# A change to a kernel

A Trainium2 kernel in raw Bass. Each change is traced through the code before it is run; then its result is given, and at the end why.

## The inputs

From the reference program:

~~~python
D_MODEL = 1024
BATCH = 1
SEQ = 512
DEPTH = 1
RWKV_HEADS = 8
RWKV_HEAD = 64
RWKV_W = RWKV_HEADS * RWKV_HEAD
DIFF_HEADS = 4
DIFF_QK = 64
DIFF_V = 2 * DIFF_QK
DIFF_W = DIFF_HEADS * DIFF_V
MIX_W = RWKV_W + DIFF_W
DECAY_LORA = 64
ICLR_LORA = 64
GATE_LORA = 160
RWKV_COLS = [RWKV_W, RWKV_W, RWKV_W, DECAY_LORA, ICLR_LORA, GATE_LORA]
SHIFT_COLS = sum(RWKV_COLS)
DIFF_COLS = [DIFF_HEADS * 2 * DIFF_QK, DIFF_HEADS * 2 * DIFF_QK, DIFF_W]
PROJ_W = SHIFT_COLS + sum(DIFF_COLS)
D_FF = 2816
FFN_RES = 0.5
Q_BLOCK = 128
NORM_EPS = 1e-6
GN_EPS = 64e-5
SUBLN_EPS = 1e-5
_first_inputs = first_inputs
_narrow_inputs = first_inputs
GRID_W = 64
CTX_LEN = 256
D_CONV = 1024
CONV_WIDTH = 31
N_HEADS = 8
QK_NOPE = 128
QK_ROPE = 64
V_DIM = 128
Q_LORA = 384
KV_LORA = 256
ROPE_THETA = 10000.0
ATTN_SCALE = (QK_NOPE + QK_ROPE) ** -0.5
D_FF_2 = ((8 * D_MODEL // 3 + 255) // 256) * 256
EPS = 1e-6
_OFF_Q = 2 * D_CONV
_OFF_KV = _OFF_Q + Q_LORA
_OFF_KR = _OFF_KV + KV_LORA
def setup_inputs(seed=0):
    out = dict(first_inputs(seed))
    for name, value in second_inputs(seed + 1).items():
        if name != "x":
            out[name + "_2"] = value
    for name, value in third_inputs(seed + 2).items():
        if name != "x":
            out[name + "_3"] = value
    return out
def setup_inputs(seed=0):
    import zlib
    import numpy as np
    out = dict(_drawn_inputs(seed))
    spreads = {}
    factors = {'g_q_2': 3.362,
     'g_kv_2': 3.874,
     'ln1_g_3': 2.697,
     'p_3': 5.81,
     'ln1_b_3': 6.504,
     'ple_gate_w_3': 8.0,
     'ple_proj_w_3': 5.798}
    for name, (base, spread) in spreads.items():
        noise = np.random.default_rng([zlib.crc32(name.encode()), seed]).standard_normal(out[name].shape)
        drawn = base * np.exp(spread * noise) if base else spread * noise
        out[name] = __import__('jax').numpy.asarray(drawn.astype(out[name].dtype))
    for name, factor in factors.items():
        out[name] = (out[name] * factor).astype(out[name].dtype)
    return out
~~~

## The kernel

This version passes the check below. Parts that the changes do not touch are left out, as marked.

~~~python
import itertools
from contextlib import ExitStack, contextmanager
import concourse.bass as bass
from concourse import mybir
F32 = mybir.dt.float32
F32R = mybir.dt.float32r
ALU = mybir.AluOpType
ACT = mybir.ActivationFunctionType
AX = mybir.AxisListType
P = 128
SEQ = 512
TT = SEQ // P
CTX = 256
KEYS = CTX + SEQ
D = 1024
DT = D // P
RAW = 3
SPLIT = 3
# ... lines 19 to 77 left out
def macro(nc, first=None, counted=True):
    first = first or MACRO_SETS[_uses[1] % 2]
    _uses[1] += counted
    m = Macro()
    with ExitStack() as ctx:
        used = [0]
        def sem(name):
            s = ctx.enter_context(nc.semaphore(f"{name}_{used[0]}", first + used[0]))
            used[0] += 1
            assert first + used[0] <= (MACRO_SETS + SEM_SETS)[1 + (first >= 150)]
            return s
        m.sem = sem
        with nc.Block() as block:
            m.block = block
            yield m
        nc.gpsimd.sem_clear(range(first, first + used[0]))
# ... lines 94 to 97 left out
def col(k, name, i=0):
    c = VEC[name] + i
    return k.vecs[:, c:c + 1]
def mat(k, name):
    return k.mats[:, MAT[name], :]
# ... lines 103 to 106 left out
def keep_busy(k, pe, bank, n, cols=slice(0, SEQ)):
    moving = k.mats[:, 0:4, :].rearrange("p m n -> p (m n)")
    for _ in range(n):
        pe.matmul(k.ps[:, bank, cols], mat(k, "ones"), moving[:, cols], start=True, stop=True)
# ... lines 111 to 122 left out
def next_hi(k, act, c):
    act.wait_ge(k.chunk_done, c + 1)
    make_hi(k, act, c + SPLIT)
def next_lo(k, dve, c):
    make_lo(k, dve, c + SPLIT)
# ... lines 128 to 133 left out
    g0 = k.chunk
# ... lines 135 to 192 left out
        def at(eng, j, b, S):
            if b % per == per - 1:
                fl = b // per
                evac(eng, j * tiles + fl, j * (tiles // 2) + fl // 2, fl % banks, S)
# ... lines 197 to 202 left out
    def __init__(self, k, ctx, n, h, banks, evac_act, evac_dve, first=104):
        self.k, self.n, self.h, self.banks = k, n, h, banks
        self.evac_act, self.evac_dve = evac_act, evac_dve
        self.g0, self.at = k.chunk, 0
# ... lines 207 to 258 left out
def norm(k, src, nt, n, width, eps, gain, dst, shift=None, center=False, scale_x=None):
# ... lines 260 to 262 left out
    with ExitStack() as ctx:
# ... lines 264 to 268 left out
        mean, total = k.ps[:, 0, 0:n], k.ps[:, 1, 0:n]
# ... lines 270 to 380 left out
class Feed:
    chunks = 2
    def __init__(self, k, m, x, gain, h, sq, tmp, rs, bank):
        self.k, self.x, self.gain, self.h, self.sq, self.tmp, self.rs = k, x, gain, h, sq, tmp, rs
        self.bank = bank
        self.hi, self.lo, self.sq_ready = m.sem("feed_hi"), m.sem("feed_lo"), m.sem("feed_sq_ready")
        self.sq_used, self.logged, self.rs_ready = m.sem("feed_sq_used"), m.sem("feed_log"), m.sem("feed_rs")
# ... lines 388 to 397 left out
        act.activation(self.rs, self.tmp, ACT.Exp, scale=-0.5).then_inc(self.rs_ready, 1)
# ... lines 399 to 409 left out
    def pe_square(self, pe, t):
        pe.wait_ge(self.sq_ready, t + 1)
        pe.matmul(self.k.ps[:, self.bank, :], mat(self.k, "ones"), self.sq[:, t % 2, :], start=t == 0,
                  stop=t == DT - 1).then_inc(self.sq_used, 1)
# ... lines 414 to 426 left out
class HalfFeed:
    chunks = 3
    def __init__(self, k, m, x, gain, h, squares, tmp, rs, bank):
        self.k, self.x, self.gain, self.h, self.squares, self.tmp, self.rs = k, x, gain, h, squares, tmp, rs
        self.bank = bank
        self.hi, self.lo, self.sq_ready = m.sem("half_hi"), m.sem("half_lo"), m.sem("half_sq_ready")
        self.pooled, self.added, self.total = m.sem("half_pooled"), m.sem("half_added"), m.sem("half_total")
        self.logged, self.rs_ready = m.sem("half_log"), m.sem("half_rs")
# ... lines 435 to 437 left out
    def act_square(self, act, t):
        act.activation(self.squares[:, t, :], self.x[:, t, :], ACT.Square).then_inc(self.sq_ready, 1)
# ... lines 440 to 447 left out
        act.activation(self.rs, self.tmp, ACT.Exp, scale=-0.5).then_inc(self.rs_ready, 1)
# ... lines 449 to 474 left out
    def pe_lead(self, pe, g0, outs, between=None):
# ... lines 476 to 498 left out
class Factor:
    def __init__(self, k, m, x, sq, tmp, rs, bank, eps=1e-6):
        self.k, self.x, self.sq, self.tmp, self.rs, self.bank, self.eps = k, x, sq, tmp, rs, bank, eps
        self.sq_ready, self.sq_used = m.sem("factor_sq_ready"), m.sem("factor_sq_used")
        self.logged, self.rs_ready = m.sem("factor_log"), m.sem("factor_rs")
# ... lines 504 to 507 left out
    def act_factor(self, act):
        act.wait_ge(self.sq_used, DT)
        act.activation(self.tmp, self.k.ps[:, self.bank, :], ACT.Ln, bias=self.k.eps[self.eps], scale=1.0 / D)\
           .then_inc(self.logged, 1)
        act.wait_ge(self.logged, 1)
        act.activation(self.rs, self.tmp, ACT.Exp, scale=-0.5).then_inc(self.rs_ready, 1)
    pe_square = Feed.pe_square
# ... lines 515 to 538 left out
        self.g0 = k.chunk
# ... lines 540 to 576 left out
        k, rs = self.k, self.feed.rs
# ... lines 578 to 634 left out
class Normed:
# ... lines 636 to 641 left out
        self.g0 = k.chunk
        k.chunk += DT * self.per
        self.y_done, self.acc_done, self.sum_done = m.sem("y_done"), m.sem("acc_done"), m.sem("sum_done")
        self.logged, self.a_ready, self.scaled = m.sem("y_log"), m.sem("a_ready"), m.sem("y_scaled")
# ... lines 646 to 678 left out
    def act(self, act):
        k = self.k
        last = DT * self.per - 1
# ... lines 682 to 703 left out
        act.activation(self.a, self.tmp, ACT.Exp, scale=-0.5).then_inc(self.a_ready, 1)
# ... lines 705 to 734 left out
class HalfNormed(Normed):
# ... lines 736 to 815 left out
    def act_factor(self, act, s):
        k, cols = self.k, HALVES[s]
        act.wait_ge(self.sum_done, s + 1)
        act.activation(self.tmp[:, cols], k.ps[:, self.bank, cols], ACT.Ln, bias=k.eps[1e-6], scale=1.0 / D)\
           .then_inc(self.logged, 1)
        act.wait_ge(self.logged, s + 1)
        act.activation(self.a[:, cols], self.tmp[:, cols], ACT.Exp, scale=-0.5).then_inc(self.a_ready, 1)
# ... lines 823 to 899 left out
        self.g0 = k.chunk
# ... lines 901 to 935 left out
        k, rs = self.k, self.feed.rs
# ... lines 937 to 1002 left out
        self.at = 0
# ... lines 1004 to 1060 left out
                dve.tensor_tensor(k.ps[:, 4:6, w - P:w], k.ps[:, 4:6, w - P:w], bcast_mid(mat(k, "after"), 2), ALU.add)\
# ... lines 1062 to 1103 left out
def rwkv_prepare(k, rw, v_tok, sig, iclr, kk, sq, th, lora, pc, w65, i65, p65, q65, one65, lora_d, bg):
# ... lines 1105 to 1111 left out
    with ExitStack() as ctx:
# ... lines 1113 to 1153 left out
        def _(act):
# ... lines 1155 to 1159 left out
            for n in range(8):
                act.wait_ge(up_done, n + 1)
                act.activation((sig if n < 4 else iclr)[:, n % 4, :], k.ps[:, up_bank(n), :], ACT.Sigmoid,
                               bias=col(k, "w0" if n < 4 else "a0", n % 4)).then_inc(sig_ready, 1)
# ... lines 1164 to 1239 left out
        self.k, self.at, self.xt, self.at_ready, self.parts = k, at, xt, at_ready, parts
# ... lines 1241 to 1318 left out
def rwkv_matrices_and_inverses(k, rw, a_t, b_t, v_tok, tri, arb, rv, y, xt, tmp, diff):
# ... lines 1320 to 1322 left out
    last = len(jobs)
# ... lines 1324 to 1417 left out
    with macro(nc, first=104, counted=False) as m:
# ... lines 1419 to 1651 left out
def at(k, name, kb, shape, dtype=F32):
    return k.nc.alloc_sbuf_tensor_at(k.name(name), shape, dtype, offset=k.arena + int(kb * 1024))
# ... lines 1654 to 1657 left out
    acc, a, rs = (at(k, n, kb + o, [P, SEQ]) for n, o in (("acc", 12), ("a", 14), ("rs", 16)))
# ... lines 1659 to 1662 left out
    sg, up, sq, acc, a, rs = block_rings(k, 126)
# ... lines 1664 to 1752 left out
def second_feed_forward(k, x, rw, yd, modx, modc, gains):
    nc = k.nc
    gain = lambda name: (lambda t: col(k, name, t))
    sg, up, sq, acc, a, rs = block_rings(k)
# ... lines 1757 to 1759 left out
    with macro(nc) as m:
# ... lines 1761 to 1771 left out
        factor = Factor(k, m, x, sq, acc, rs, 4)
# ... lines 1773 to 1822 left out
        rs = first_feed_forward(k, x, vecs, mats, x_t, rw, hm)
# ... lines 1824 to 1833 left out
        rs = second_feed_forward(k, x, rw, yd, modx, modc, gains)
# ... lines 1835 to 1856 left out
    for i, (m, scale, g) in enumerate(((modx, 8, "g_mix"), (modc, 8, "g_mix"), (modx, 32, "g_ffn"))):
# ... lines 1858 to 1861 left out
        self.k, self.x, self.gain, self.shift, self.rs, self.val, self.h = k, x, gain, shift, rs, val, h
# ... lines 1863 to 1887 left out
        g0 = k.chunk
# ... lines 1889 to 2006 left out
        g0 = k.chunk
# ... lines 2008 to 2389 left out
def merge_branches(k, x, u, gates, modx, rs, x_saved):
# ... lines 2391 to 2393 left out
    total, mean = at(k, "conv_total", 17, [P, SEQ]), at(k, "conv_mean", 19, [P, SEQ])
    sq, rs_c, tmp = at(k, "conv_sq", 22, [P, 4, SEQ]), at(k, "conv_factor", 30, [P, SEQ]), at(k, "conv_log", 32, [P, SEQ])
    mid = [u[:, t, HALO:HALO + SEQ] for t in range(DT)]
    with macro(k.nc) as m:
        copies = Copies(k, m, [x[:, t, :] for t in range(DT)], oh)
        factor = Factor(k, m, x, sq, tmp[:, :], rs, 5)
# ... lines 2400 to 2404 left out
        g0 = k.chunk
# ... lines 2406 to 2415 left out
        def _(pe):
# ... lines 2417 to 2434 left out
            def chunk(i, h):
# ... lines 2436 to 2560 left out
def gated_feed_forward(k, x, modx, gain, rs, pool_in):
# ... lines 2562 to 2564 left out
    mean, rs3 = at(k, "mean", 140, [P, SEQ]), at(k, "ln_factor", 142, [P, SEQ])
    with macro(k.nc) as m:
# ... lines 2567 to 2577 left out
        g0 = k.chunk
# ... lines 2579 to 2589 left out
        def _(pe):
# ... lines 2591 to 2625 left out
            pe.matmul(k.ps[:, 6, :], mat(k, "ones"), acc, start=True, stop=True).then_inc(mean_done, 1)
            pe.wait_ge(sq_added, DT - 1)
            pe.matmul(k.ps[:, 5, :], mat(k, "ones"), rs, start=True, stop=True).then_inc(power_done, 1)
# ... lines 2629 to 2632 left out
            for i in range(2, 4):
# ... lines 2634 to 2637 left out
                mm.then_inc(k.chunk_done, 1)
            keep_busy(k, pe, 4, 3)
        @m.block.scalar
        def _(act):
# ... lines 2642 to 2653 left out
            for i in range(3 * DT):
# ... lines 2655 to 2657 left out
                if i % 3 == 2:
                    f = i // 3
                    act.wait_ge(x_out, f + 1)
                    if f >= 2:
                        act.wait_ge(sq_added, max(1, f - 2))
                    act.activation(sq[:, f % 2, :], x[:, f, :], ACT.Square).then_inc(sq_ready, 1)
            act.wait_ge(mean_done, 1)
            act.activation(mean[:, :], k.ps[:, 6, :], ACT.Copy, scale=1.0 / D).then_inc(mean_ready, 1)
            for t in range(DT):
                act.wait_ge(centred, t + 1)
                if t == 0:
                    act.wait_ge(sq_added, DT - 1)
                spread.act_tile(act, t)
            act.wait_ge(var_ready, 1)
            act.activation(rs3[:, :], rs3[:, :], ACT.Ln).then_inc(logged, 1)
            act.wait_ge(logged, 1)
            act.activation(rs3[:, :], rs3[:, :], ACT.Exp, scale=-0.5).then_inc(spread.rs_ready, 1)
# ... lines 2675 to 2680 left out
        def _(dve):
# ... lines 2682 to 2685 left out
            def square_add(f):
                dve.wait_ge(sq_ready, f + 1)
                if f == 1:
                    dve.tensor_tensor(rs, sq[:, 0, :], sq[:, 1, :], ALU.add).then_inc(sq_added, 1)
                else:
                    dve.wait_ge(sq_added, f - 1)
                    dve.tensor_tensor(rs, rs, sq[:, f % 2, :], ALU.add).then_inc(sq_added, 1)
# ... lines 2693 to 2711 left out
            for i in range(3 * DT):
                next_lo(k, dve, gd + i)
                if i % 3 == 2:
                    f = i // 3
                    dve.scalar_tensor_tensor(x[:, f, :], k.ps[:, f % 4, :], modx[:, 40 + f:41 + f], x[:, f, :],
                                             ALU.mult, ALU.add).then_inc(x_out, 1)
                    dve.wait_ge(x_out, f + 1)
# ... lines 2719 to 2727 left out
            dve.wait_ge(mean_ready, 1)
            for t in range(DT):
                dve.scalar_tensor_tensor(x[:, t, :], x[:, t, :], g_final(t), mean[:, :], ALU.mult, ALU.subtract)\
                   .then_inc(centred, 1)
            dve.wait_ge(power_done, 1)
            dve.tensor_scalar(a, k.ps[:, 5, :], 1e-5 / D, 1e-11, ALU.mult, ALU.add).then_inc(floor_ready, 1)
            dve.wait_ge(floor_ready, 1)
            dve.wait_ge(spread.sq_used, DT)
            dve.scalar_tensor_tensor(rs3[:, :], k.ps[:, 7, :], 1.0 / D, a, ALU.mult, ALU.add).then_inc(var_ready, 1)
            dve.wait_ge(spread.rs_ready, 1)
            dve.wait_ge(centred, DT)
# ... lines 2739 to 2746 left out
def norm_tiles(k, tiles, gain, scale, eps, ones="ones", bg=Idle(), slices=0, place=None):
    n_tiles = len(tiles)
    assert n_tiles % 4 == 0
    with ExitStack() as ctx:
        sb = lambda n: ctx.enter_context(k.nc.sbuf_tensor(k.name(n), [P, 4, SEQ], F32))
        sq, lg, rs = place or (sb("sq"), sb("lg"), sb("rs"))
        block, sq_ready, sum_ready, log_ready, rs_ready, done = ctx.enter_context(
# ... lines 2754 to 2759 left out
        def _(pe):
            for n in range(n_tiles):
                pe.wait_ge(sq_ready, n + 1)
# ... lines 2763 to 2769 left out
        def _(act):
            for first in range(0, n_tiles, 4):
                for n in range(first, first + 4):
                    if n >= 4:
                        act.wait_ge(sum_ready, n - 3)
                    act.activation(sq[:, n % 4, :], tiles[n], ACT.Square).then_inc(sq_ready, 1)
                for n in range(first, first + 4):
                    act.wait_ge(sum_ready, n + 1)
                    if n >= 4:
                        act.wait_ge(rs_ready, n - 3)
                    act.activation(lg[:, n % 4, :], k.ps[:, n % 4, :], ACT.Ln, bias=k.eps[eps], scale=scale)\
                       .then_inc(log_ready, 1)
                for n in range(first, first + 4):
# ... lines 2783 to 2785 left out
                    act.activation(rs[:, n % 4, :], lg[:, n % 4, :], ACT.Exp, scale=-0.5)\
                       .then_inc(rs_ready, 1)
                bg.act(act, gaps[first // 4])
        @block.vector
        def _(dve):
            for n in range(n_tiles):
                dve.wait_ge(rs_ready, n + 1)
# ... lines 2793 to 2799 left out
def branches_front(k, h, qkv, pool_in, mix, k_tok, v_tok, beta, nbeta, g, egc, ekg, egl, mix_d, mix_saved):
# ... lines 2801 to 2804 left out
    rs, sig = at(k, "norm_factor", 129.25, [P, 4, SEQ]), at(k, "pool_gate", 129.25, [P, 4, SEQ])
    ba = at(k, "ba", 137.25, [P, SEQ])
    v, e, u1, ln, rc, sp_ = (at(k, n, 117 + 2 * i, [P, SEQ])
# ... lines 2808 to 2812 left out
    pool_chunk, g0 = b0 + 1 + POOL_AT, b0 + 26
# ... lines 2814 to 2821 left out
    with macro(k.nc, 107) as m:
        ba_kept, pre_ready, tap_done, silu_done = (m.sem(n) for n in ("ba_kept", "pre_ready", "tap_done", "silu_done"))
        sq_ready, sum_ready, log_ready, rs_ready, normed = (
            m.sem(n) for n in ("sq_ready", "sum_ready", "log_ready", "rs_ready", "normed"))
# ... lines 2826 to 2828 left out
        (v_ready, abs_ready, e_ready, ln_ready, u_ready, rc_ready, ratio, plus, beta_ready, a_ready, na_ready, g_ready,
         rows_turned, kept, summed) = (m.sem(n) for n in (
             "v_ready", "abs_ready", "e_ready", "ln_ready", "u_ready", "rc_ready", "ratio", "plus", "beta_ready",
             "a_ready", "na_ready", "g_ready", "rows_turned", "kept", "summed"))
        turned, copied, scaled = (m.sem(n) for n in ("turned", "copied", "scaled"))
# ... lines 2834 to 2840 left out
        def _(gp):
# ... lines 2842 to 2857 left out
            for n in range(2 * DT):
# ... lines 2859 to 2861 left out
                gp.tensor_tensor(chunks(sq[:, n % 2, :]), tile(n), tile(n), ALU.mult).then_inc(sq_ready, 1)
        @m.block.tensor
        def _(pe):
            def chunk(c, bank):
# ... lines 2866 to 2868 left out
                mm.then_inc(k.chunk_done, 1)
            def square_sum(n):
                pe.wait_ge(sq_ready, n + 1)
# ... lines 2872 to 2891 left out
            for f in range(3 * DT):
                if f == POOL_AT:
# ... lines 2894 to 2897 left out
                    for o in range(DT):
# ... lines 2899 to 2902 left out
                        mm.then_inc(pool_done if o < DT - 1 else k.chunk_done, 1)
# ... lines 2904 to 2912 left out
            for i in range(DT):
# ... lines 2914 to 2931 left out
                if i == 4:
# ... lines 2933 to 2940 left out
                    mm.then_inc(summed, 1)
# ... lines 2942 to 2944 left out
        def _(act):
# ... lines 2946 to 2950 left out
            for f in range(3 * DT):
# ... lines 2952 to 2978 left out
                if f >= 8 and f % 4 == 0 and f < 24:
                    for n in range(f - 8, f - 4):
                        act.wait_ge(log_ready, n + 1)
                        act.activation(rs[:, n % 4, :], rs[:, n % 4, :], ACT.Exp, scale=-0.5).then_inc(rs_ready, 1)
            silu(3 * DT - 1)
            act.wait_ge(normed, 2 * DT)
            for i in range(DT):
# ... lines 2986 to 2991 left out
                if i == 1:
                    act.activation(na[r, 0:1], col(k, "a_log")[r, :], ACT.Exp).then_inc(a_ready, 1)
# ... lines 2994 to 2996 left out
                    act.activation(e[r, :], u1[r, :], ACT.Exp, scale=-1.0).then_inc(e_ready, 1)
                    act.wait_ge(u_ready, 1)
                    act.activation(ln[r, :], rc[r, :], ACT.Ln).then_inc(ln_ready, 1)
# ... lines 3000 to 3003 left out
                if i == 5:
                    act.wait_ge(summed, 1)
# ... lines 3006 to 3010 left out
        def _(dve):
            def window(i):
# ... lines 3013 to 3015 left out
                dve.scalar_tensor_tensor(d[:, i, 16:], src[:, pad + 16:], 1.0 / w, u[:, pad + 16:], ALU.mult,
                                         ALU.subtract).then_inc(diff, 1)
# ... lines 3018 to 3020 left out
                dve.tensor_tensor(d[:, i, 0:16], d[:, i, 0:16], u[:, pad:pad + 16], ALU.subtract).then_inc(diff, 1)
            next_lo(k, dve, b0)
            for f in range(3 * DT):
# ... lines 3024 to 3043 left out
                if f >= 9 and f % 4 in (1, 2):
                    first = 4 * ((f - 9) // 4) + 2 * (f % 4 - 1)
                    for n in range(first, first + 2):
                        dve.wait_ge(rs_ready, n + 1)
                        dve.scalar_tensor_tensor(tile(n), tile(n), P ** -0.5 if n < DT else 1.0,
                                                 chunks(rs[:, n % 4, :]), ALU.mult, ALU.mult).then_inc(normed, 1)
            dve.tensor_scalar(v[r, :], ba[r, :], col(k, "dt_bias")[r, :], None, ALU.add).then_inc(v_ready, 1)
            for i in range(DT):
# ... lines 3052 to 3055 left out
                if i == 1:
# ... lines 3057 to 3069 left out
                    dve.tensor_tensor(e[r, :], e[r, :], ln[r, :], ALU.mult).then_inc(ratio, 1)
# ... lines 3071 to 3083 left out
                if i >= 6:
                    dve.wait_ge(kept, 4)
                    dve.wait_ge(copied, DT)
                    for T in range(2 * i - 12, 2 * i - 10):
                        kt = k_tok[:, 2 * T:2 * T + 2, :].rearrange("p c (a n) -> p (c a) n", n=P)
                        dve.tensor_tensor(kt, kt, bcast_last(by_pair(ekg[:, 2 * T:2 * T + 2, :]), P), ALU.mult)\
                           .then_inc(scaled, 1)
def delta_matrices_and_inverses(k, q, key, tmp, nbeta, g, at, attn, xt, inverse_tmp, bg):
# ... lines 3092 to 3100 left out
    with stage(k.nc, *names, *more) as (block, gm_ready, gb_ready, d_ready, cum_ready, decay_ready, eg_ready,
# ... lines 3102 to 3203 left out
        def _(act):
            for n in range(units):
# ... lines 3206 to 3209 left out
                act.activation(dec, k.ps[:, 0, 0:256], ACT.Exp).then_inc(decay_ready, 1)
# ... lines 3211 to 3215 left out
                act.activation(eg, k.ps[:, 1, :], ACT.Exp).then_inc(eg_ready, 1)
# ... lines 3217 to 3260 left out
class Centred:
    def __init__(self, k, m, x, sq, mean, rs, eps):
        self.k, self.x, self.sq, self.mean, self.rs, self.eps = k, x, sq, mean, rs, eps
        self.mean_done, self.mean_ready, self.centred = m.sem("mean_done"), m.sem("mean_ready"), m.sem("centred")
        self.sq_ready, self.sq_used = m.sem("ln_sq_ready"), m.sem("ln_sq_used")
        self.logged, self.rs_ready = m.sem("ln_log"), m.sem("ln_rs")
    def pe_mean(self, pe, t, bank):
        mm = pe.matmul(self.k.ps[:, bank, :], mat(self.k, "ones"), self.x[:, t, :], start=t == 0, stop=t == DT - 1)
        if t == DT - 1:
            mm.then_inc(self.mean_done, 1)
    def pe_square(self, pe, r, t, bank):
        pe.wait_ge(self.sq_ready, DT * r + t + 1)
        pe.matmul(self.k.ps[:, bank, :], mat(self.k, "ones"), self.sq[:, t % 2, :], start=t == 0, stop=t == DT - 1)\
          .then_inc(self.sq_used, 1)
    def act_mean(self, act, r, bank):
        act.wait_ge(self.mean_done, r + 1)
        act.activation(self.mean, self.k.ps[:, bank, :], ACT.Copy, scale=1.0 / D).then_inc(self.mean_ready, 1)
    def act_square(self, act, r, t):
        n = DT * r + t
        act.wait_ge(self.centred, n + 1)
        if n >= 2:
            act.wait_ge(self.sq_used, n - 1)
        act.activation(self.sq[:, t % 2, :], self.x[:, t, :], ACT.Square).then_inc(self.sq_ready, 1)
    def act_factor(self, act, r, bank):
        act.wait_ge(self.sq_used, DT * (r + 1))
        act.activation(self.rs, self.k.ps[:, bank, :], ACT.Ln, bias=self.k.eps[self.eps], scale=1.0 / D)\
           .then_inc(self.logged, 1)
        act.wait_ge(self.logged, r + 1)
        act.activation(self.rs, self.rs, ACT.Exp, scale=-0.5).then_inc(self.rs_ready, 1)
    def dve_centre(self, dve, t):
        dve.tensor_tensor(self.x[:, t, :], self.x[:, t, :], self.mean, ALU.subtract).then_inc(self.centred, 1)
def delta_scan_and_close(k, q, key, k_tok, v_tok, xt, attn, beta, egc, egl, o, gate, h, mix_d, p_d, out, bg, slices):
# ... lines 3293 to 3302 left out
    mean, rs = at(k, "ln_mean", 76, [P, SEQ]), at(k, "ln_factor3", 78, [P, SEQ])
# ... lines 3304 to 3307 left out
    stacked = [(a, b, o) for a in range(4) for b, o in enumerate(both)]
# ... lines 3309 to 3312 left out
    heads = lambda ap: ap.rearrange("p (h n) -> p h n", n=64)
    gaps = bg.gaps(*slices * 8)
    g0 = k.chunk
    gp0 = g0 + DT
    gm = gp0 + 2
    gg = gm + 4 * half
# ... lines 3319 to 3325 stand in the diff
        osq_ready, osum, olog, ors_ready, onormed = (
            m.sem(n) for n in ("o_sq_ready", "o_sum", "o_log", "o_rs_ready", "o_normed"))
        mix_in, gated, merged, o_hi, o_lo = (m.sem(n) for n in ("mix_in", "gated", "merged", "o_hi", "o_lo"))
        half_out, x_out = m.sem("x_half_out"), m.sem("x_out")
        ln = Centred(k, m, x, sq, mean[:, :], rs[:, :], 1e-5)
        feed = Shift(k, m, lambda t: x[:, t, :], lambda t: col(k, "ln1_g", t), lambda t: col(k, "ln1_b", t),
                     rs[:, :], lambda t: x[:, t, :], h)
# ... lines 3333 to 3339 stand in the diff
            else:
                eng.wait_ge(p_done, f - f // 4 + 1)
        @m.block.sync
        def _(sp):
            for j in range(8):
                if j == 6:
                    sp.wait_ge(s_done, 6)
                    sp.dma_start(mixes[0][:, :, :], mix_d[:, 0:6, :]).then_inc(mix_in, 16)
# ... lines 3348 to 3361 stand in the diff
            sp.wait_ge(stored, 16 * DT)
        @m.block.tensor
        def _(pe):
            def head_sum(j):
                pe.wait_ge(osq_ready, j + 1)
                if j:
                    pe.wait_ge(olog, j)
                pe.matmul(o_sum, mat(k, "ones"), osq[:, :], start=True, stop=True).then_inc(osum, 1)
# ... lines 3370 to 3406 left out
            def lead(c, ready, hp, banks):
                pe.wait_ge(k.split_ready, c + 2)
                for t in range(DT):
                    pe.wait_ge(ready, t + 1)
                    for n in range(2):
                        mm = products(k, pe, c + n, k.ps[:, banks[n], :], hp[0][:, t, :], hp[1][:, t, :], t * P,
                                      t == 0, t == DT - 1)
                        if t == DT - 1:
                            mm.then_inc(k.chunk_done, 1)
            def chunk(c, hp, bank):
# ... lines 3417 to 3419 left out
                mm.then_inc(k.chunk_done, 1)
            keep_busy(k, pe, 0, 9)
            lead(g0, o_lo, (oh, ol), (0, 1))
            for i in range(2, DT):
                pe.wait_ge(k.split_ready, g0 + i + 1)
                if i >= 4:
                    pe.wait_ge(x_out, i - 3)
                chunk(g0 + i, (oh, ol), i % 4)
                pe.wait_ge(x_out, i - 1)
                ln.pe_mean(pe, i - 2, 6)
            def p_out(f):
# ... lines 3431 to 3435 left out
                elif f < 6:
                    pe.wait_ge(x_out, f + 3)
# ... lines 3438 to 3442 left out
                mm.then_inc(k.chunk_done if f % 4 == 3 else p_done, 1)
            pe.wait_ge(x_out, 7)
            ln.pe_mean(pe, 6, 6)
            p_out(0)
            pe.wait_ge(x_out, 8)
            ln.pe_mean(pe, 7, 6)
            p_out(1)
            p_out(2)
            for t in range(DT):
                ln.pe_square(pe, 0, t, 7)
# ... lines 3453 to 3456 left out
            for half_no in range(2):
                c = gm + 2 * half * half_no
                first = 0
                if half_no == 0:
                    pe.wait_ge(ln.mean_ready, 1)
                    pe.wait_ge(ln.logged, 1)
                    lead(c, feed.lo, h, ring)
                    first = 2
                for i in range(first, half):
# ... lines 3466 to 3471 left out
                    chunk(c + i, h, ring[n % 4])
                c += half
                for f in range(DT):
                    n = DT * (half_no + 1) + f
                    for b in range(2):
                        pe.wait_ge(k.split_ready, c + 2 * f + b + 1)
                        if b == 0:
                            pe.wait_ge(pp_left, 6)
                            pe.wait_ge(x_out, n - 3)
# ... lines 3481 to 3484 left out
                                          mid[1][:, 8 * b + t, :], t * P, b == 0 and t == 0, b == 1 and t == 7)
                        mm.then_inc(k.chunk_done, 1)
            pe.wait_ge(relu_ready, 2 * half)
            lead(gg, r_lo, h, ring)
            for i in range(2, DT):
                pe.wait_ge(k.split_ready, gg + i + 1)
# ... lines 3491 to 3503 stand in the diff
            for j in range(7):
                if j:
                    gp.wait_ge(s_ready, j)
                    gp.wait_ge(o_done, j)
                else:
# ... lines 3509 to 3514 stand in the diff
                bg.act(act, gap)
                if bg.ended(gap):
                    act.preload_act_table_set("natural_log_exp_and_others")
            def head_factor(j):
                act.wait_ge(osum, j + 1)
                if j:
                    act.wait_ge(onormed, j)
                act.activation(ors[:, :], o_sum, ACT.Ln, bias=k.eps[1e-6], scale=1.0 / P).then_inc(olog, 1)
                act.wait_ge(olog, j + 1)
                act.activation(ors[:, :], ors[:, :], ACT.Exp, scale=-0.5).then_inc(ors_ready, 1)
            act.preload_act_table_set("natural_log_exp_and_others")
            for j in range(8):
# ... lines 3527 to 3531 left out
                act.activation(osq[:, :].rearrange("p (b n) -> p b n", b=2), o_new, ACT.Square).then_inc(osq_ready, 1)
# ... lines 3533 to 3539 left out
            for i in range(DT):
                next_hi(k, act, g0 + i)
# ... lines 3542 to 3548 left out
            ln.act_mean(act, 0, 6)
            keep_p(1)
            for t in range(DT):
                ln.act_square(act, 0, t)
                if t == 3:
                    next_hi(k, act, gp0)
            ln.act_factor(act, 0, 7)
            for t in range(DT):
# ... lines 3557 to 3559 left out
                if t == 5:
                    next_hi(k, act, gp0 + 1)
            for half_no in range(2):
                c = gm + 2 * half * half_no
                for i in range(half):
                    n = half * half_no + i
                    next_hi(k, act, c + i)
                    if n >= 4:
                        act.wait_ge(mid_lo, n - 3)
                    act.activation(relu[:, n % 4, :], k.ps[:, ring[n % 4], :], ACT.Relu).then_inc(relu_ready, 1)
                    act.wait_ge(relu_ready, n + 1)
                    act.activation(relu[:, n % 4, :], relu[:, n % 4, :], ACT.Square).then_inc(relu_sq, 1)
                for i in range(half):
                    next_hi(k, act, c + half + i)
                    if half_no and i % 2:
# ... lines 3575 to 3592 stand in the diff
                dve.wait_ge(ors_ready, j + 1)
                dve.wait_ge(o_kept, j + 1)
                dve.scalar_tensor_tensor(o_at(j), o_at(j), col(k, "o_norm"), heads(ors[:, :]), ALU.mult, ALU.mult)\
                   .then_inc(onormed, 1)
            for j in range(8):
                dve.wait_ge(ks_ready, j + 1)
                dve.tensor_tensor(r0[:, :, :], turned(k.ps[:, 0, :]), bcast_last(egc[:, j, :], P), ALU.mult)\
                   .then_inc(scaled, 1)
                dve.wait_ge(scaled, j + 1)
                dve.tensor_tensor(r0[:, :, :], turned(v_tok[:, j, :]), r0[:, :, :], ALU.subtract)\
# ... lines 3603 to 3630 left out
            for t in range(DT):
# ... lines 3632 to 3634 left out
                dve.tensor_tensor(ol[:, t, :], o[:, t, :], oh[:, t, :].bitcast(F32), ALU.subtract).then_inc(o_lo, 1)
            def residual(n, f, bank):
# ... lines 3637 to 3639 left out
                dve.scalar_tensor_tensor(x[:, f, :], h[1][:, f, :].bitcast(F32), ALPHA, x[:, f, :], ALU.mult,
                                         ALU.add).then_inc(x_out, 1)
            for i in range(DT):
                next_lo(k, dve, g0 + i)
                residual(i, i, i % 4)
                if i == 2:
                    dve.wait_ge(p_hi, 1)
                    dve.tensor_tensor(pl[:, :, :], p[:, :, :], ph[:, :, :].bitcast(F32), ALU.subtract)\
                       .then_inc(p_lo, 1)
            dve.wait_ge(x_out, DT)
            dve.wait_ge(ln.mean_ready, 1)
            for t in range(DT):
                ln.dve_centre(dve, t)
            next_lo(k, dve, gp0)
            dve.wait_ge(ln.rs_ready, 1)
            dve.wait_ge(ln.centred, DT)
            feed.dve_val(dve, 0)
            for t in range(DT):
# ... lines 3658 to 3660 left out
                if t == 5:
                    next_lo(k, dve, gp0 + 1)
            def r_low(f):
                dve.wait_ge(r_hi, f + 1)
                dve.tensor_tensor(h[1][:, f, :], x[:, f, :], h[0][:, f, :].bitcast(F32), ALU.subtract)\
                   .then_inc(r_lo, 1)
            for half_no in range(2):
                c = gm + 2 * half * half_no
                for i in range(half):
                    n = half * half_no + i
                    next_lo(k, dve, c + i)
# ... lines 3672 to 3674 left out
                    dve.tensor_tensor(mid[1][:, i, :], relu[:, n % 4, :], mid[0][:, i, :].bitcast(F32),
                                      ALU.subtract).then_inc(mid_lo, 1)
                for i in range(half):
                    next_lo(k, dve, c + half + i)
# ... lines 3679 to 3681 left out
                    if half_no == 0:
                        residual(DT + f, f, f % 4)
                        continue
                    dve.wait_ge(x_out, DT + f + 1)
                    dve.tensor_tensor(x[:, f, :], x[:, f, :], k.ps[:, f % 4, :], ALU.add).then_inc(x_out, 1)
                    if f:
# ... lines 3688 to 3709 stand in the diff
    with ExitStack() as ctx:
        beta, nbeta, g, egc, ekg = (at(k, n, 144 + i / 8, [P, 8, 4])
                                    for i, n in enumerate(("beta", "nbeta", "g", "egc", "ekg")))
        egl = at(k, "egl", 144.625, [P, 8, 8])
        mix_saved = ctx.enter_context(nc.semaphore("mix_saved", 106))
        def act_evac(act, i, bg):
# ... lines 3716 to 3727 left out
        bg = Background(k, ctx, 16, h, (6, 7), act_evac, dve_evac)
# ... lines 3729 to 3735 left out
        nc.gpsimd.sem_clear(range(104, 107))
# ... lines 3737 to 3742 left out
def bass_three_blocks(nc, wstream, vecs, mats, x_t, lora, g_up, c_rows, wmod, ctx_t, rope_t, p_t, out):
    _uses[0] = _uses[1] = 0
    k = Kit()
    k.nc, k.wstream, k.chunk = nc, wstream, 0
# ... lines 3747 to 3751 left out
    with ExitStack() as ctx:
        sb = lambda n, s, d=F32: ctx.enter_context(nc.sbuf_tensor(n, s, d))
        k.ps = ctx.enter_context(nc.psum_tensor("ps", [P, 8, 512], F32))
        k.raw = sb("raw", [P, RAW, CHUNK])
        k.whi = sb("whi", [P, SPLIT, CHUNK], F32R)
        k.wlo = sb("wlo", [P, SPLIT, CHUNK], F32R)
        k.landed = [ctx.enter_context(nc.semaphore(f"landed{s}", 248 + s)) for s in range(RAW)]
        k.chunk_done, k.hi_ready, k.split_ready = (
            ctx.enter_context(nc.semaphore(n, 252 + i)) for i, n in enumerate(("chunk_done", "w_hi_ready", "w_split")))
# ... lines 3761 to 3763 left out
        k.eps = {e: k.epsb[:, i:i + 1] for i, e in enumerate((1e-6, 64e-5, 1e-5, 10.397207708399179))}
        k.eps["two15"] = k.epsb[:, 3:4]
        k.half = sb("half_gains", [P, 2 * DT])
        k.wmod, k.c_rows, k.mod_x, k.mod_c = wmod, c_rows, sb("mod_x", [P, 48]), sb("mod_c", [P, 16])
        x = sb("x", [P, DT, SEQ])
        k.arena = PERSISTENT
        rs, modx, modc, gains = first_block(k, x, vecs, mats, x_t, lora, g_up)
        h, pool_in = second_block(k, x, rs, modx, modc, gains, ctx_t, rope_t)
        third_block(k, h, pool_in, x, p_t, out)
        with stage(nc, "stream_end") as (block, _):
            @block.sync
            def _(sp):
                last = k.chunk + SPLIT + RAW
                for s in range(RAW):
                    sp.wait_ge(k.landed[s], 16 * len(range(s, last, RAW)))
def _tiles(w):
    import numpy as np
    kk, f = -(-w.shape[0] // P), -(-w.shape[1] // P)
    out = np.zeros((kk * P, f * P), np.float32)
    out[:w.shape[0], :w.shape[1]] = w
    return out.reshape(kk, P, f, P).transpose(0, 2, 1, 3)
def _chunks(tiles):
    import numpy as np
    out = np.zeros((P, 8, P), np.float32)
    for i, t in enumerate(tiles):
# ... lines 3789 to 3809 left out
def _matrices():
# ... lines 3811 to 3813 left out
    m = {
        "ident": i == j, "ones": np.ones((P, P)), "ones64": same,
# ... lines 3816 to 3818 left out
        "count": np.ones((P, 1)) * np.concatenate(
# ... lines 3820 to 3836 left out
def _stream(i, stop):
# ... lines 3838 to 3840 left out
    if stop > 1:
        w = g("w_in")
        rw, df = w[:, :1824], w[:, 1824:]
        s += _dense(np.concatenate([rw[:, 1536:1664], rw[:, 1664:1824],
                                    np.zeros((D, 96), np.float32)], 1))
# ... lines 3846 to 3928 left out
~~~

## The check

Each version is built for the chip and then run in the instruction-level simulator with its race detector on. The run must end, and the outputs must be finite and agree with the reference within bounds. A version can fail by a data race, a semaphore race, a deadlock, NaN or inf, wrong values, a read of memory that it has not written, or a refusal by the build. The simulator fills memory that was never written with NaN and refuses most reads of bytes that still belong to an earlier tile.

## Change 1, to the kernel above

~~~diff
--- before.py
+++ after.py
@@ -3319,7 +3319,17 @@
     k.chunk += DT + 2 + 4 * half + DT
     p_bank = (4, 5, 0, 1, 2, 3, 4, 5)
     ring = (6, 7, 4, 5)
-    with macro(k.nc, 150) as m:
+    shift, seen, summed, square = (at(k, n, 64 + 2 * i, [P, SEQ])[:, :] for i, n in enumerate(
+        ("tail_shift", "tail_seen", "tail_sum", "tail_mean_square")))
+    squares = at(k, "tail_squares", 80, [P, DT, SEQ])
+    tail = ("seen_added", "seen_sum", "shift_ready", "shifted", "front_shifted", "back_shifted", "all_added",
+            "sq_ready", "sq_added", "mean_done", "power_done", "mean_ready", "square_ready", "var_ready", "factor",
+            "centred", "scaled", "pool_centred", "pool_scaled")
+    HEAD, OWN = 4, 5
+    with macro(k.nc, 150) as m, ExitStack() as ctx:
+        (seen_added, seen_sum, shift_ready, shifted, front_shifted, back_shifted, all_added, tail_sq, sq_added,
+         tail_mean, tail_power, mean_ready, square_ready, var_ready, factor, tail_centred, tail_scaled, pool_centred,
+         pool_scaled) = (ctx.enter_context(k.nc.semaphore("tail_" + n, 107 + i)) for i, n in enumerate(tail))
         (zeroed, ks_ready, scaled, r0_ready, u_done, vn_ready, s_done, decayed, s_ready, o_done, o_kept) = (
             m.sem(n) for n in ("zeroed", "ks_ready", "scaled", "r0_ready", "u_done", "vn_ready", "s_done", "decayed",
                                "s_ready", "o_done", "o_kept"))
@@ -3333,7 +3343,8 @@
         p_in, p_hi, p_lo, p_done, pp_left = (m.sem(n) for n in ("p_in", "p_hi", "p_lo", "p_done", "p_left"))
         relu_ready, relu_sq, mid_hi, mid_lo = (m.sem(n) for n in ("relu_ready", "relu_sq", "mid_hi", "mid_lo"))
         r_hi, r_lo, sig_ready, ple_ready = (m.sem(n) for n in ("r_hi", "r_lo", "ple_sigmoid", "ple_product"))
-        last_scaled, last_ready, stored = (m.sem(n) for n in ("last_scaled", "last_ready", "stored"))
+        last_ready, stored = (m.sem(n) for n in ("last_ready", "stored"))
+        leaving = (0, 5, 1, 6, 2, 3, 7, 4)
         def p_produced(eng, f):
             if f % 4 == 3:
                 eng.wait_ge(k.chunk_done, gp0 + f // 4 + 1)
@@ -3348,14 +3359,14 @@
                     sp.wait_ge(r0_ready, 2)
                     sp.dma_start(mixes[1][:, :, :], mix_d[:, 6:8, :]).then_inc(mix_in, 16)
                 bg.sp(sp, gaps[3 * j:3 * j + 3])
-            for c in range(g0, gg + DT):
+            for c in range(g0, gg + DT - SPLIT - RAW):
                 next_load(k, sp, c)
                 if c == g0:
                     sp.wait_ge(onormed, 8)
                     sp.wait_ge(o_done, 8)
                     sp.dma_start(p[:, :, :], p_d.rearrange("p (a n) -> p a n", a=2)).then_inc(p_in, 16)
-            for t in range(DT):
-                sp.wait_ge(last_ready, t + 1)
+            for n, t in enumerate(leaving):
+                sp.wait_ge(last_ready, n + 1)
                 sp.dma_start(out[:, t * SEQ:(t + 1) * SEQ], x[:, t, :]).then_inc(stored, 16)
             sp.wait_ge(p_in, 16)
             sp.wait_ge(mix_in, 32)
@@ -3491,13 +3502,19 @@
                 if i >= 4:
                     pe.wait_ge(sig_ready, i - 3)
                 chunk(gg + i, h, ring[i % 4])
-                pe.wait_ge(x_out, 3 * DT + i - 1)
-                ln.pe_mean(pe, i - 2, 0)
-            for t in range(DT - 2, DT):
-                pe.wait_ge(x_out, 3 * DT + t + 1)
-                ln.pe_mean(pe, t, 0)
-            for t in range(DT):
-                ln.pe_square(pe, 1, t, 1)
+                if i == HEAD:
+                    pe.wait_ge(seen_added, HEAD - 1)
+                    pe.matmul(k.ps[:, 0, :], mat(k, "ones"), seen, start=True, stop=True).then_inc(seen_sum, 1)
+            pe.wait_ge(all_added, DT - 2)
+            pe.matmul(k.ps[:, 1, :], mat(k, "ones"), summed, start=True, stop=False)
+            pe.wait_ge(sq_added, DT - 2)
+            pe.matmul(k.ps[:, 2, :], mat(k, "ones"), squares[:, 0, :], start=True, stop=False)
+            keep_busy(k, pe, 3, 1)
+            pe.wait_ge(x_out, 4 * DT)
+            pe.matmul(k.ps[:, 1, :], mat(k, "ones"), x[:, DT - 1, :], start=False, stop=True).then_inc(tail_mean, 1)
+            pe.wait_ge(tail_sq, DT)
+            pe.matmul(k.ps[:, 2, :], mat(k, "ones"), squares[:, DT - 1, :], start=False, stop=True)\
+              .then_inc(tail_power, 1)
         @m.block.gpsimd
         def _(gp):
             gp.memset(s2[:, 0, :, :], 0.0).then_inc(zeroed, 1)
@@ -3509,6 +3526,29 @@
                     gp.wait_ge(zeroed, 1)
                 gp.tensor_tensor(s2[:, (j + 1) % 2, :, :], s2[:, j % 2, :, :], bcast_last(egl[:, j, :], P),
                                  ALU.mult).then_inc(decayed, 1)
+            for t in range(1, HEAD):
+                gp.wait_ge(x_out, 3 * DT + t + 1)
+                if t > 1:
+                    gp.wait_ge(seen_added, t - 1)
+                gp.tensor_tensor(seen, x[:, 0, :] if t == 1 else seen, x[:, t, :], ALU.add).then_inc(seen_added, 1)
+            gp.wait_ge(shift_ready, 1)
+            for t in (DT - 2, DT - 1):
+                gp.tensor_tensor(x[:, t, :], x[:, t, :], shift, ALU.subtract).then_inc(shifted, 1)
+            for t in range(3, 6):
+                gp.wait_ge(x_out, 3 * DT + t + 1)
+                gp.tensor_tensor(x[:, t, :], x[:, t, :], shift, ALU.subtract).then_inc(back_shifted, 1)
+            for t in range(1, DT - 1):
+                gp.wait_ge(tail_sq, t + 1)
+                if t > 1:
+                    gp.wait_ge(sq_added, t - 1)
+                gp.tensor_tensor(squares[:, 0, :], squares[:, 0, :], squares[:, t, :], ALU.add).then_inc(sq_added, 1)
+            gp.wait_ge(mean_ready, 1)
+            for t in range(OWN, DT):
+                gp.tensor_tensor(x[:, t, :], x[:, t, :], mean[:, :], ALU.subtract).then_inc(pool_centred, 1)
+            gp.wait_ge(factor, 2)
+            for t in range(OWN, DT):
+                gp.wait_ge(pool_centred, t - OWN + 1)
+                gp.tensor_tensor(x[:, t, :], x[:, t, :], rs[:, :], ALU.mult).then_inc(pool_scaled, 1)
         @m.block.scalar
         def _(act):
             def gates(gap):
@@ -3575,18 +3615,36 @@
                         act.wait_ge(x_out, 2 * DT + i // 2 + 1)
                         act.activation(h[0][:, i // 2, :], x[:, i // 2, :], ACT.Copy).then_inc(r_hi, 1)
             for i in range(DT):
-                next_hi(k, act, gg + i)
+                if i < DT - SPLIT:
+                    next_hi(k, act, gg + i)
+                else:
+                    act.wait_ge(k.chunk_done, gg + i + 1)
                 if i >= 4:
                     act.wait_ge(x_out, 3 * DT + i - 3)
                 act.activation(sig[:, i % 4, :], k.ps[:, ring[i % 4], :], ACT.Sigmoid).then_inc(sig_ready, 1)
-            act.preload_act_table_set("natural_log_exp_and_others")
-            ln.act_mean(act, 1, 0)
-            for t in range(DT):
-                ln.act_square(act, 1, t)
-            ln.act_factor(act, 1, 1)
-            for t in range(DT):
-                act.wait_ge(last_scaled, t + 1)
-                act.activation(x[:, t, :], x[:, t, :], ACT.Identity, bias=col(k, "ln2_b", t)).then_inc(last_ready, 1)
+                if i == HEAD:
+                    act.wait_ge(seen_sum, 1)
+                    act.activation(shift, k.ps[:, 0, :], ACT.Copy, scale=1.0 / (HEAD * P)).then_inc(shift_ready, 1)
+                if i == 5:
+                    for t in range(6):
+                        act.wait_ge(front_shifted if t < 3 else back_shifted, t % 3 + 1)
+                        act.activation(squares[:, t, :], x[:, t, :], ACT.Square).then_inc(tail_sq, 1)
+                if i == DT - 1:
+                    act.preload_act_table_set("natural_log_exp_and_others")
+                if i >= 6:
+                    act.wait_ge(x_out, 3 * DT + i + 1)
+                    act.activation(squares[:, i, :], x[:, i, :], ACT.Square).then_inc(tail_sq, 1)
+            act.wait_ge(tail_mean, 1)
+            act.activation(mean[:, :], k.ps[:, 1, :], ACT.Copy, scale=1.0 / D).then_inc(mean_ready, 1)
+            act.activation(square, k.ps[:, 1, :], ACT.Square, scale=1.0 / D).then_inc(square_ready, 1)
+            act.wait_ge(var_ready, 1)
+            act.activation(rs[:, :], square, ACT.Ln, bias=k.eps[1e-5]).then_inc(factor, 1)
+            act.wait_ge(factor, 1)
+            act.activation(rs[:, :], rs[:, :], ACT.Exp, scale=-0.5).then_inc(factor, 1)
+            for t in leaving:
+                act.wait_ge(*((tail_scaled, t + 1) if t < OWN else (pool_scaled, t - OWN + 1)))
+                act.activation(x[:, t, :], x[:, t, :], ACT.Identity, bias=col(k, "ln2_b", t),
+                               scale=col(k, "ln2_g", t)).then_inc(last_ready, 1)
         @m.block.vector
         def _(dve):
             def head_norm(j):
@@ -3688,22 +3746,46 @@
                         r_low(f - 1)
             r_low(DT - 1)
             for i in range(DT):
-                next_lo(k, dve, gg + i)
+                if i < DT - SPLIT:
+                    next_lo(k, dve, gg + i)
                 dve.wait_ge(sig_ready, i + 1)
                 dve.wait_ge(pp_left, i + 1)
                 dve.tensor_tensor(sig[:, i % 4, :], sig[:, i % 4, :], pp[:, i, :], ALU.mult).then_inc(ple_ready, 1)
                 dve.wait_ge(ple_ready, i + 1)
-                dve.wait_ge(x_out, 2 * DT + i + 1)
+                if i < 6:
+                    dve.wait_ge(x_out, 2 * DT + i + 1)
+                else:
+                    dve.wait_ge(shifted, i - 5)
                 dve.tensor_tensor(x[:, i, :], x[:, i, :], sig[:, i % 4, :], ALU.add).then_inc(x_out, 1)
-            dve.wait_ge(x_out, 4 * DT)
-            dve.wait_ge(ln.mean_ready, 2)
-            for t in range(DT):
-                ln.dve_centre(dve, t)
-            dve.wait_ge(ln.rs_ready, 2)
-            dve.wait_ge(ln.centred, 2 * DT)
-            for t in range(DT):
-                dve.scalar_tensor_tensor(x[:, t, :], x[:, t, :], col(k, "ln2_g", t), rs[:, :], ALU.mult, ALU.mult)\
-                   .then_inc(last_scaled, 1)
+                if i == HEAD:
+                    dve.wait_ge(shift_ready, 1)
+                    for t in range(3):
+                        dve.tensor_tensor(x[:, t, :], x[:, t, :], shift, ALU.subtract).then_inc(front_shifted, 1)
+                    dve.wait_ge(front_shifted, 2)
+                    dve.tensor_tensor(summed, x[:, 0, :], x[:, 1, :], ALU.add).then_inc(all_added, 1)
+                    dve.wait_ge(front_shifted, 3)
+                    dve.wait_ge(all_added, 1)
+                    dve.tensor_tensor(summed, summed, x[:, 2, :], ALU.add).then_inc(all_added, 1)
+                for t in {5: (3, 4, 5), 6: (6,)}.get(i, ()):
+                    if t < 6:
+                        dve.wait_ge(back_shifted, t - 2)
+                    else:
+                        dve.wait_ge(x_out, 3 * DT + t + 1)
+                    dve.wait_ge(all_added, t - 1)
+                    dve.tensor_tensor(summed, summed, x[:, t, :], ALU.add).then_inc(all_added, 1)
+            dve.wait_ge(mean_ready, 1)
+            dve.tensor_tensor(x[:, 0, :], x[:, 0, :], mean[:, :], ALU.subtract).then_inc(tail_centred, 1)
+            dve.wait_ge(square_ready, 1)
+            dve.wait_ge(tail_power, 1)
+            dve.scalar_tensor_tensor(square, k.ps[:, 2, :], 1.0 / D, square, ALU.mult, ALU.subtract)\
+               .then_inc(var_ready, 1)
+            for t in range(1, OWN):
+                dve.tensor_tensor(x[:, t, :], x[:, t, :], mean[:, :], ALU.subtract).then_inc(tail_centred, 1)
+            dve.wait_ge(factor, 2)
+            for t in range(OWN):
+                dve.wait_ge(tail_centred, t + 1)
+                dve.tensor_tensor(x[:, t, :], x[:, t, :], rs[:, :], ALU.mult).then_inc(tail_scaled, 1)
+    k.nc.gpsimd.sem_clear(range(107, 107 + len(tail)))
 def deltanet(k, qkv, h, pool_in, gate, mix_d, p_d, out):
     nc = k.nc
     q, key, v = by_chunk(qkv, 0), by_chunk(qkv, 1), qkv[:, 16:24, :]
~~~

### Trace

1. The hunks, in order.
- Set-up: SBUF tiles `shift`, `seen`, `summed`, `square` at 64, 66, 68 and 70 KiB, `squares` at 80 to 96 KiB, and 19 semaphores from 107.
- Semaphore names: `last_scaled` goes and `leaving` appears.
- Sync queue: the load loop ends at `gg + DT - SPLIT - RAW`, and the stores follow `leaving`.
- PE: `seen` goes into bank 0, the sum into bank 1, the squares into bank 2, and a filler into bank 3.
- GpSimd: sums, shifts, square sums, centring and scaling.
- ScalarE: splits stop at `DT - SPLIT`; squares, mean, factor and final affine follow.
- VectorE: splits stop likewise; shifts, `summed`, variance, and tiles 0 to 4 follow. Then comes a clear of 107 to 125.

2. Semaphores. `tail` holds 19 names, so 107 + 18 = 125, below the macro's 150. `mix_saved` is 106, so there is no overlap with it. The clear covers `range(107, 126)` and stands after the macro's block ends. Within the block each new semaphore's increments come from one engine: for example `factor` only from ScalarE and `shifted` only from GpSimd. This closes.

3. Split counts. PE at i waits for `k.split_ready` of `gg + i + 1`. The loops now split at i = 0 to 4, producing chunks `gg+3` to `gg+7`. Chunk `gg+7` is the last one consumed, so nothing is missing. ScalarE at i = 5, 6, 7 waits `k.chunk_done` directly before it reads the bank. This closes.

4. Could the middle of the loop lock up? At i = 4 PE runs its chunk, then waits `seen_added` 3, which needs `x_out` 28, VectorE's i = 3. That needs `sig_ready` 4, already posted. ScalarE at i = 4 posts `sig_ready` 5 and then waits `seen_sum`. VectorE at i = 4 posts `x_out` 29 and waits `shift_ready`. GpSimd shifts tiles 6 and 7, then 3, 4 and 5 at `x_out` 28, 29 and 30. VectorE's i = 5 needs `sig_ready` 6, which ScalarE posts before it enters its six squares. At i = 6 VectorE waits `shifted` 1, already posted. No cycle forms.

5. Could the shift overwrite a tile still being summed? `seen` reads tiles 0 to 3 and posts `seen_added` 3. PE waits for that, ScalarE waits for `seen_sum`, and every shift waits `shift_ready`, or follows on GpSimd after that wait. The reads therefore finish first. Tiles 6 and 7 are shifted before their ple addition, and `dve.wait_ge(shifted, i - 5)` gates that addition, so the result carries the same shift.

6. Sums. `all_added` runs 1, 2, then t = 3 to 6 waiting 2 to 5, ending at 6 = DT - 2. PE waits 6, adds `summed`, then adds `x[:, 7, :]` after `x_out` 32. `sq_added` ends at 6 for t = 1 to 6; PE adds `squares[:, 0, :]` and then `squares[:, 7, :]` after `tail_sq` 8. Each bank has one start and one stop, and bank 3's filler does not touch their written bits, since the Trainium skill's page "PSUM — Partial Sum Buffer" confines the clearing to the bank the matmul writes. Banks 0 to 3 were last read by VectorE for `x_out` up to 24, long before 28.

7. Variance and scaling. `square` holds the squared mean, and VectorE forms the mean of squares minus it after `square_ready` and `tail_power`. ScalarE adds eps in `Ln` and takes `Exp` at `factor` 2. GpSimd touches only SBUF here. Its tiles 5, 6 and 7 and VectorE's 0 to 4 are disjoint, and each final activation waits for its own `pool_scaled` or `tail_scaled`. `last_ready` is counted by n, matching `leaving`. Whose bytes lie at 64 to 72 and 80 to 96 KiB is in left-out declarations, so nothing is claimed about them.

8. The shortened loads. The old loop called `next_load(k, sp, c)` for every c to `gg + DT - 1`; the new one leaves out six, c = `gg+2` to `gg+7`. Does anything still count those DMAs? The body of `next_load` is left out. The printed ring fixes its likely meaning: `next_hi` and `next_lo` split `c + SPLIT`, freeing a raw slot, and the load that follows them is chunk `c + SPLIT + RAW`. The last chunk used is `gg + DT - 1`, which equals `k.chunk - 1`, so the six dropped loads are pure overrun and compute does not need them.

9. Counting their completions. `bass_three_blocks` ends with `last = k.chunk + SPLIT + RAW` and `sp.wait_ge(k.landed[s], 16 * len(range(s, last, RAW)))` for s = 0, 1, 2. The diff changes neither this nor `k.chunk += DT + 2 + 4 * half + DT`. With N for `k.chunk`, the old stream loaded the first 6 and then one per consumed chunk: N + 6, exactly `last`. The new stream loads N.

10. With N = 3q as an example, each slot gets 16·q, while the wait asks 16·(q + 2). For other remainders the shortfall is also two loads per slot, because six consecutive chunks hit each of the three slots twice. Could other increments fill it? The semaphores at 248 to 250 are the stream's own, and no later load is printed after the third block; `stream_end` only waits. Could the old count have had six spare? Its end formula names the prologue depth SPLIT + RAW plus every chunk, leaving no slack on the printed lines. The Sync queue therefore waits at s = 0 for an increment that no instruction posts.

11. Weighing. The changed tail is ordered consistently on the printed lines. The missing six loads against the unchanged end wait act on every schedule, after the output stores have been issued. The forecast is that the run never ends: a hang at `stream_end`. The residual doubt lies in the unseen body of `next_load` and the unseen users of the arena.

Verdict before the run: it deadlocks (chance of passing: 7 in 100).

### Result

The version deadlocked.

~~~text
DeadlockException: Deadlock detected!
simulate(): machine quiescent with 5 timeline(s) still parked — deadlock:
  Core 0: SP is stuck at I-27737 (EventSemaphore): landed0 (Sem248) is 2384 and must be >= 2416. Everything found on this core that adds to it has run; SP I-23539 (DMACopy, kernel.py:112) is the last in program order.
  Core 0: PL is stuck at I-27748 (EventSemaphore, just before kernel.py:74): barrier_Pool_Activation_PE_DVE_SP_gather (Sem96) is 3 and must be >= 4. SP I-27745 (Drain) would add 1, but comes 2 instructions after I-27737, where SP is stuck.
  Core 0: ACT is stuck at I-27740 (EventSemaphore): barrier_Pool_Activation_PE_DVE_SP_release (Sem97) is 0 and must be >= 1. PL I-27749 (EventSemaphore, just before kernel.py:74) would add 4, but comes 1 instruction after I-27748, where PL is stuck.
  Core 0: PE is stuck at I-27742 (EventSemaphore): barrier_Pool_Activation_PE_DVE_SP_release (Sem97) is 0 and must be >= 1. PL I-27749 (EventSemaphore, just before kernel.py:74) would add 4, but comes 1 instruction after I-27748, where PL is stuck.
  Core 0: DVE is stuck at I-27744 (EventSemaphore): barrier_Pool_Activation_PE_DVE_SP_release (Sem97) is 0 and must be >= 1. PL I-27749 (EventSemaphore, just before kernel.py:74) would add 4, but comes 1 instruction after I-27748, where PL is stuck.
~~~

## Trying a fix

Step 10 found it: SP waits at `landed0` for 2416, 151 loads, but 149 gave 2384. The change ends loading at `gg + DT - SPLIT - RAW`. The end wait must count only loads issued; restoring six unused loads would undo that trim, so `last` is the place.

~~~diff
--- before.py
+++ after.py
@@ -3856,5 +3856,5 @@
             @block.sync
             def _(sp):
-                last = k.chunk + SPLIT + RAW
+                last = k.chunk
                 for s in range(RAW):
                     sp.wait_ge(k.landed[s], 16 * len(range(s, last, RAW)))
~~~

With `last = k.chunk`, each slot waits for exactly the chunks below the final count: 16 * 149 = 2384 on `landed0`, the value reached. The same two-load surplus leaves slots 1 and 2, and the four barrier waits then follow. The risk is a fault the hang hid, such as wrong output values from the new tail or an overlap in the arena tiles; all its waits have passed and its printed ordering holds, so a pass is likely. Chance of passing: 88 in 100.

The patched version passed the check.

The pass confirms that all three slots reach their new totals and that the new tail keeps its order and values in the simulator; the patched version was not run on a chip. A pass alone does not show that no slot exceeds its total. The patch cures the fault: the final wait asks only for loads that are issued, and the trimmed loads stay trimmed. For slot 0 the message shows that the new total, 2384, is everything that adds to `landed0`. That the waits on slots 1 and 2 also cover every load issued rests on the reading of the left-out body of `next_load`. It gives up nothing. The loop bound, together with the splits that stop at `DT - SPLIT`, was the other place, at the cost of six unused loads and three unused splits.

## Why change 1 failed

The deciding rule, in the code and the message, is that a wait cannot ask for more than its increments supply. Before the change, the load loop ran to `gg + DT`, so the look-ahead loads were posted and the end formula matched them. A chip would be harmed too: the Trainium skill's "Debugging Trainium Hangs" names unsatisfiable semaphore waits as a cause of hangs (not run).

The trace in hindsight. The forecast was right, and for the right cause; steps 9 and 10 decided it. One slip, without effect on the forecast: step 1 lists `leaving` under semaphore names, but it is a tuple of tile indices that sets the order of the stores. Steps 8 and 9 rested on the left-out body of `next_load`, read from the ring; the message confirms the shortfall for slot 0. The failing run never reached the waits of slots 1 and 2; the patched version passes them. Step 7 left the arena bytes at 64 to 72 and 80 to 96 KiB open; the patched version carries the same tail, which settles them for the simulator only.

To carry over. When a change drops DMAs, even prefetches that no compute needs, recount every later wait on their completion semaphores, including an end-of-kernel drain that lies outside the changed function.
